# A change to a kernel

A Trainium2 kernel in Tile for eight cores. Each change is traced through the code before it is run; then its result is given, and at the end why.

## The reference

~~~python
import jax, jax.numpy as jnp
from jax import lax
import numpy as np
D_MODEL = 2048
BATCH = 1
SEQ = 512
DEPTH = 1
D_RWKV = D_MODEL // 2
D_POOL = D_MODEL - D_RWKV
HEAD_SIZE = 64
N_HEADS = D_RWKV // HEAD_SIZE
DECAY_LORA = 64
ICLR_LORA = 64
VRES_LORA = 32
POOL_WINDOWS = (2, 4, 8, 16)
N_POOL_GROUPS = len(POOL_WINDOWS)
POOL_GROUP_DIM = D_POOL // N_POOL_GROUPS
D_PLE = 256
N_SHIFT = 3 * D_RWKV + DECAY_LORA + ICLR_LORA
N_IN = N_SHIFT + D_RWKV + 2 * D_POOL
RMS_EPS = 1e-6
GN_EPS = 64e-5
KK_EPS = 1e-12
kernel_name = "hybrid_rwkv7_multiscale_pool_trunk"
def rms_norm(x, g):
    xf = x.astype(jnp.float32)
    y = xf * lax.rsqrt(jnp.mean(xf * xf, axis=-1, keepdims=True) + RMS_EPS)
    return (y * g.astype(jnp.float32)).astype(x.dtype)
def token_shift(s):
    return jnp.pad(s, ((0, 0), (1, 0), (0, 0)))[:, :-1]
def wkv7_scan(r, w, k, v, kk, a):
    B, T, H, N = r.shape
    def step(S, inp):
        r_t, w_t, k_t, v_t, kk_t, a_t = inp
        sa = jnp.einsum('bhvk,bhk->bhv', S, -kk_t)
        S = (S * w_t[:, :, None, :]
             + sa[..., None] * (kk_t * a_t)[:, :, None, :]
             + v_t[..., None] * k_t[:, :, None, :])
        y_t = jnp.einsum('bhvk,bhk->bhv', S, r_t)
        return S, y_t
    xs = tuple(jnp.moveaxis(t, 1, 0) for t in (r, w, k, v, kk, a))
    S0 = jnp.zeros((B, H, N, N), jnp.float32)
    _, ys = lax.scan(step, S0, xs)
    return jnp.moveaxis(ys, 0, 1)
def head_group_norm(y, w, b):
    B, T, H, N = y.shape
    mean = jnp.mean(y, axis=-1, keepdims=True)
    var = jnp.mean(jnp.square(y - mean), axis=-1, keepdims=True)
    yn = (y - mean) * lax.rsqrt(var + GN_EPS)
    return yn.reshape(B, T, H * N) * w.astype(jnp.float32) + b.astype(jnp.float32)
def causal_multiscale_pool(u):
    B, T, _ = u.shape
    ug = u.astype(jnp.float32).reshape(B, T, N_POOL_GROUPS, POOL_GROUP_DIM)
    c = jnp.cumsum(ug, axis=1)
    pos = jnp.arange(1, T + 1, dtype=jnp.float32)
    means = []
    for g, win in enumerate(POOL_WINDOWS):
        cg = c[:, :, g]
        prev = jnp.pad(cg, ((0, 0), (win, 0), (0, 0)))[:, :T]
        cnt = jnp.minimum(pos, jnp.float32(win))
        means.append((cg - prev) / cnt[None, :, None])
    mean = jnp.stack(means, axis=2)
    return mean - ug
def setup_float32(seed: int = 0) -> dict:
    key = jax.random.key(0)
    ks = jax.random.split(key, 24)
    f32 = jnp.float32
    nrm = lambda k, s, sc: jax.random.normal(k, s, f32) * sc
    L = DEPTH
    return {
        "x": nrm(ks[0], (BATCH, SEQ, D_MODEL), 1.0),
        "p": nrm(ks[1], (DEPTH, BATCH, SEQ, D_PLE), 1.0),
        "norm_g": 1.0 + nrm(ks[2], (L, D_MODEL), 0.02),
        "w_in": nrm(ks[3], (L, D_MODEL, N_IN), D_MODEL ** -0.5),
        "mu": jax.random.uniform(ks[4], (L, N_SHIFT), f32),
        "w0": jax.random.uniform(ks[5], (L, D_RWKV), f32, minval=-6.0, maxval=1.0),
        "w_up": nrm(ks[6], (L, DECAY_LORA, D_RWKV), 0.1 * DECAY_LORA ** -0.5),
        "a0": nrm(ks[7], (L, D_RWKV), 0.1),
        "a_up": nrm(ks[8], (L, ICLR_LORA, D_RWKV), 0.1 * ICLR_LORA ** -0.5),
        "v0": nrm(ks[9], (L - 1, D_RWKV), 0.1),
        "v_down": nrm(ks[10], (L - 1, D_RWKV, VRES_LORA), D_RWKV ** -0.5),
        "v_up": nrm(ks[11], (L - 1, VRES_LORA, D_RWKV), 0.5 * VRES_LORA ** -0.5),
        "k_k": 0.85 + nrm(ks[12], (L, D_RWKV), 0.02),
        "k_a": 1.0 + nrm(ks[13], (L, D_RWKV), 0.02),
        "r_k": nrm(ks[14], (L, N_HEADS, HEAD_SIZE), 0.1),
        "ln_w": 1.0 + nrm(ks[15], (L, D_RWKV), 0.02),
        "ln_b": nrm(ks[16], (L, D_RWKV), 0.01),
        "w_pool": nrm(ks[17], (L, N_POOL_GROUPS, POOL_GROUP_DIM, POOL_GROUP_DIM), POOL_GROUP_DIM ** -0.5),
        "pool_scale": 0.5 + nrm(ks[18], (L, D_POOL), 0.05),
        "w_out": nrm(ks[19], (L, D_MODEL, D_MODEL), D_MODEL ** -0.5),
        "w_ple": nrm(ks[20], (L, D_PLE, D_MODEL), D_PLE ** -0.5),
        "w_pg": nrm(ks[21], (L, D_MODEL, D_MODEL), D_MODEL ** -0.5),
        "b_pg": nrm(ks[22], (L, D_MODEL), 0.01),
        "final_g": 1.0 + nrm(ks[23], (D_MODEL,), 0.02),
    }
def reference_float32(x, p, norm_g, w_in, mu, w0, w_up, a0, a_up, v0, v_down, v_up, k_k, k_a, r_k,
              ln_w, ln_b, w_pool, pool_scale, w_out, w_ple, w_pg, b_pg, final_g):
    B, T, _ = x.shape
    dt = x.dtype
    f32 = jnp.float32
    v_first = None
    o1 = D_RWKV
    o2 = 2 * D_RWKV
    o3 = 3 * D_RWKV
    o4 = o3 + DECAY_LORA
    for i in range(DEPTH):
        h = rms_norm(x, norm_g[i])
        z = jnp.einsum('btd,dn->btn', h, w_in[i])
        zs = z[..., :N_SHIFT]
        g_rwkv = z[..., N_SHIFT:N_SHIFT + D_RWKV]
        u = z[..., N_SHIFT + D_RWKV:N_SHIFT + D_RWKV + D_POOL]
        g_pool = z[..., N_SHIFT + D_RWKV + D_POOL:]
        zs = zs + (token_shift(zs) - zs) * mu[i]
        r = zs[..., :o1]
        k = zs[..., o1:o2]
        v = zs[..., o2:o3]
        wd = zs[..., o3:o4]
        ad = zs[..., o4:]
        w_loglog = -jax.nn.softplus(-(w0[i] + jnp.tanh(wd) @ w_up[i])) - 0.5
        decay = jnp.exp(-jnp.exp(w_loglog.astype(f32)))
        a = jax.nn.sigmoid(a0[i] + ad @ a_up[i])
        if i == 0:
            v_first = v
        else:
            nu = jax.nn.sigmoid(v0[i - 1] + (v @ v_down[i - 1]) @ v_up[i - 1])
            v = v + (v_first - v) * nu
        kk = (k * k_k[i]).astype(f32).reshape(B, T, N_HEADS, HEAD_SIZE)
        kk = kk / jnp.maximum(jnp.linalg.norm(kk, axis=-1, keepdims=True), KK_EPS)
        k = k * (1.0 + (a - 1.0) * k_a[i])
        rh = r.astype(f32).reshape(B, T, N_HEADS, HEAD_SIZE)
        kh = k.astype(f32).reshape(B, T, N_HEADS, HEAD_SIZE)
        vh = v.astype(f32).reshape(B, T, N_HEADS, HEAD_SIZE)
        ah = a.astype(f32).reshape(B, T, N_HEADS, HEAD_SIZE)
        wh = decay.reshape(B, T, N_HEADS, HEAD_SIZE)
        y = wkv7_scan(rh, wh, kh, vh, kk, ah)
        y = head_group_norm(y, ln_w[i], ln_b[i])
        bonus = jnp.sum(rh * kh * r_k[i].astype(f32), axis=-1, keepdims=True) * vh
        y_rwkv = (y + bonus.reshape(B, T, D_RWKV)).astype(dt) * jax.nn.silu(g_rwkv)
        d = causal_multiscale_pool(u).astype(dt)
        y_pool = jnp.einsum('btgc,gcd->btgd', d, w_pool[i]).reshape(B, T, D_POOL)
        y_pool = y_pool * pool_scale[i] * jax.nn.silu(g_pool)
        y_mix = jnp.concatenate([y_rwkv, y_pool], axis=-1)
        x = x + jnp.einsum('btc,cd->btd', y_mix, w_out[i])
        gate = jax.nn.sigmoid(jnp.einsum('btd,de->bte', x, w_pg[i]) + b_pg[i])
        x = x + gate * jnp.einsum('btq,qd->btd', p[i], w_ple[i])
    return rms_norm(x, final_g)
_drawn_inputs = setup_float32
def setup_float32(seed=0):
    import zlib
    import numpy as np
    out = dict(_drawn_inputs(seed))
    spreads = {}
    factors = {'norm_g': 3.573,
     'w_up': 52.104,
     'a0': 3.607,
     'a_up': 3.809,
     'k_k': 200.0,
     'k_a': 7.509,
     'ln_w': 64.0,
     'ln_b': 200.0,
     'pool_scale': 21.985,
     'b_pg': 200.0,
     'final_g': 23.773,
     'p': 8.0,
     'w_ple': 8.0,
     'w_pg': 8.0}
    for name, (base, spread) in spreads.items():
        noise = np.random.default_rng([zlib.crc32(name.encode()), seed]).standard_normal(out[name].shape)
        drawn = base * np.exp(spread * noise) if base else spread * noise
        out[name] = __import__('jax').numpy.asarray(drawn.astype(out[name].dtype))
    for name, factor in factors.items():
        out[name] = (out[name] * factor).astype(out[name].dtype)
    return out
def setup_inputs():
    return {k: jnp.asarray(v).astype(jnp.bfloat16) for k, v in setup_float32(0).items()}
def reference(**inputs):
    out = reference_float32(**{k: v.astype(jnp.float32) for k, v in inputs.items()})
    return jax.tree.map(lambda v: v.astype(jnp.bfloat16), out)
~~~

## The kernel

This version passes the check below. Parts that the changes do not touch are left out, as marked.

~~~python
import math
import ml_dtypes
import numpy as np
import concourse.bass as bass
from concourse import mybir
BF = mybir.dt.bfloat16
F32 = mybir.dt.float32
ACT = mybir.ActivationFunctionType
ALU = mybir.AluOpType
C8 = ("core_a", "core_b", "hbm")
SYNC = mybir.DependencyInfo(mybir.DependencyClass.Sync, mybir.DependencyReason.DATA)
def input_shard_spec():
# ... lines 13 to 33 left out
def _consts():
    i = np.arange(128)
    row, col = i[:, None], i[None, :]
# ... lines 37 to 44 left out
    for s in LEVELS:
        m = (row // (2 * s) == col // (2 * s)) & ((row // s) % 2 == 1) & ((col // s) % 2 == 0)
        parts["h%d" % s] = (m | (row == col)).astype(np.float32)
    parts["ones64"] = same.astype(np.float32) / 64.0
    for w in range(4):
        k = np.arange(128)[:, None]
        parts["sel%d" % w] = ((k < 16) & (k % 8 == 2 * w + col // 64)).astype(np.float32)
    parts["center"] = parts["ident"] - same.astype(np.float32) / 64.0
# ... lines 53 to 70 left out
def kernel(tc, ins, outs):
    nc = tc.nc
    V, S, G, P, Y = nc.vector, nc.scalar, nc.gpsimd, nc.tensor, nc.sync
    off, cst_np = _consts()
    ncst = cst_np.shape[1]
    cst_d = nc.inline_tensor(cst_np)
    band_d = nc.inline_tensor(_bands())
    out = outs[0]
    w_in = ins["w_in"][0].rearrange("(a p) n -> p a n", p=128)
    CS = 0.5 * math.exp(-0.5)
    with tc.sbuf_pool(name="sb", bufs=1) as sb, tc.sbuf_pool(name="wk", bufs=2) as wk, tc.psum_pool(
        name="ps", bufs=1
    ) as ps:
        def T(shape, dt, name):
            return sb.tile(shape, dt, name=name)
        def zt(name):
            return ps.tile([128, 512], F32, name=name, tag="z", bufs=2)
        def trt(name):
            return ps.tile([128, 1024], BF, name=name, tag="z", bufs=2)
# ... lines 90 to 96 stand in the diff
        yd = T([128, 18 * 512], BF, "yd")
        ygp = yd[:, 0:4096].rearrange("p (r t) -> p r t", r=8)
        dg = yd[:, 4096:].rearrange("p (r t) -> p r t", r=10)
        fing = yd[:, 0:8256].rearrange("p (w r f) -> p w r f", w=4, r=8)
        xg = hg[:].rearrange("p a t -> p (a t)").rearrange("p (w r a t) -> p w r a t", w=4, r=8, a=2)
# ... lines 102 to 108 stand in the diff
            def bcast(dst, src, **kw):
                sem = next(sem_iter)
                inc = cc.remote_dma_broadcast_einops(dst, src, remote_sem=sem, **kw)
                cc.wait_inc(sem, inc, acquire=[dst])
            order = tc.manual_schedule(engines={getattr(mybir.EngineType, e) for e in ("SP", "Pool", "PE")})
            order.__enter__()
# ... lines 115 to 124 stand in the diff
            def C(name, w=128):
                return cst[:, off[name] : off[name] + w]
            def wload(name, col, n=128, dep=None):
                w = sb.tile([128, 16, n], BF, name=name, tag="w", bufs=5)
                d = Y.dma_start(out=w[:], in_=w_in[:, :, bass.ds(col, n)])
                if dep is not None:
                    tc.add_manual_dep(d.ins, dep.ins.name, SYNC, reason="after h is ready")
                return w
            w_l = sb.tile([128, 16, 128], BF, name="w_l", tag="w", bufs=5)
            Y.dma_start(out=w_l[:], in_=w_in[:, :, 3072:3200])
            pid = Y.partition_id()
            pgrp = P.partition_id() >> 1
            prow = T([128, 128], BF, "prow")
            V.memset(prow[:], 0.0)
            Y.dma_start(
                out=prow[0:3, :], in_=ins["mu"][0, 0:3072].rearrange("(a n) -> a n", a=3)[:, bass.ds(pid * 128, 128)]
            )
            w_k = wload("w_k", pid * 128 + 1024)
            names = ["mu_r", "mu_k", "mu_v", "mu_l", "w0", "a0", "k_k", "k_a", "r_k", "ln_w", "ln_b", "pool_scale"]
            pi = {n: i for i, n in enumerate(names)}
            S.dma_start(out=prow[3:4, :], in_=ins["mu"][0:1, 3072:3200])
            for n in names[4:]:
                src = ins[n].rearrange("a b c -> a (b c)") if n == "r_k" else ins[n]
                (G if pi[n] < 9 else S).dma_start(out=prow[pi[n] : pi[n] + 1, :], in_=src[0:1, :])
# ... lines 149 to 160 stand in the diff
            gpp = bank[4][:].bitcast(BF)
# ... lines 162 to 188 stand in the diff
            wup = T([128, 128], BF, "wup")
            aup = T([128, 128], BF, "aup")
            V.memset(wup[64:128, :], 0.0)
            V.memset(aup[0:64, :], 0.0)
            S.dma_start(out=wup[0:64, :], in_=ins["w_up"][0])
            S.dma_start(out=aup[64:128, :], in_=ins["a_up"][0])
# ... lines 195 to 218 stand in the diff
            for kk in range(16):
                if kk == 15:
# ... lines 221 to 229 stand in the diff
            w_r = wload("w_r", pid * 128, 128, last)
            w_v = wload("w_v", pid * 128 + 2048, 128, last)
            Y.dma_start(out=cst[:, 384:], in_=cst_d[:, 384:])
# ... lines 233 to 235 left out
            def late(eng, dst, src):
                d = eng.dma_start(out=dst, in_=src)
                tc.add_manual_dep(d.ins, last.ins.name, SYNC, reason="after h is ready")
            band = T([128, 3, 128], BF, "band")
            late(Y, band[:].rearrange("p a b -> p (a b)"), band_d[bass.ds((pid >> 1) * 128, 128), :])
            wpl = T([128, 2, 128], BF, "wpl")
            late(Y, wpl[:], ins["w_pool"][0, 0].rearrange("(a p) n -> p a n", p=128))
            wo = T([128, 16, 256], BF, "wo")
            late(Y, wo[:], ins["w_out"][0].rearrange("(a p) n -> p a n", p=128))
            wple = T([128, 2, 256], BF, "wple")
            late(Y, wple[:], ins["w_ple"][0].rearrange("(a p) n -> p a n", p=128))
            bpg = T([128, 256], BF, "bpg")
            G.memset(bpg[:], 0.0)
            late(Y, bpg[0:1, :], ins["b_pg"][0:1, :])
            fgb = T([128, 256], BF, "fgb")
            late(Y, fgb[:], ins["final_g"][:].unsqueeze(0).broadcast_to([128, 256]))
            wpg = T([128, 16, 256], BF, "wpg")
            late(Y, wpg[:], ins["w_pg"][0].rearrange("(a p) n -> p a n", p=128))
            xT = T([128, 8, 2, 64], BF, "xT")
            S.copy(out=xT[:].rearrange("p (a j) b t -> p j b a t", a=2)[:, :, 0].rearrange("p j a t -> p j a t"),
                   in_=xp.rearrange("p (j b a t) -> p j b a t", j=4, b=2, a=2)[:, :, 0])
            S.copy(out=xT[:].rearrange("p (a j) b t -> p j b a t", a=2)[:, :, 1],
                   in_=xp.rearrange("p (j b a t) -> p j b a t", j=4, b=2, a=2)[:, :, 1])
            lnb = T([128, 1], F32, "lnb")
            G.memset(lnb[:], 8.0 * math.log(2.0))
            lblo = T([128, 1], BF, "lblo")
            G.memset(lblo[:], 0.0)
            smask = T([128, 8, 64], BF, "smask")
            G.memset(smask[:], 1.0)
            G.memset(smask[:, :, 0:1], 0.0)
            eP = T([128, 8, 65], F32, "eP")
            G.memset(eP[:, :, 0:1], 1.0)
            ar = T([128, 4, 2, 2, 128], BF, "ar")
            G.memset(ar[:], 0.0)
            b_tc = T([128, 4, 2, 128], BF, "b_tc")
            k_tc = T([128, 4, 2, 128], BF, "k_tc")
            G.memset(b_tc[:], 0.0)
            G.memset(k_tc[:], 0.0)
            wz = T([128, 4, 4, 64], BF, "wz")
            G.memset(wz[:], 0.0)
            Qp = T([128, 4, 3, 64], BF, "Qp")
            G.memset(Qp[:], 0.0)
            ST = T([128, 8, 128], BF, "ST")
            G.memset(ST[:, 0], 0.0)
            def zmm(acc, w, low=False, hooks={}):
                for kk in range(16):
                    if kk in hooks:
                        hooks[kk]()
                    if low and kk == 15:
                        for k0 in range(16):
                            P.matmul(
                                acc[:, 0:1], lhsT=w[:, KT[k0], :], rhs=hlg[:, 0, k0 : k0 + 1], start=False, stop=False
# ... lines 288 to 310 stand in the diff
            rkb = T([128, 128], BF, "rkb")
            def col(n):
                return pc[:, pi[n] : pi[n] + 1]
            def params():
                pp = bank[4][:].bitcast(BF)
                P.transpose(pp[:, 0:128], prow[:], C("ident"))
                V.tensor_copy(out=pc[:, 0:12], in_=pp[:, 0:12])
                V.tensor_scalar(out=pd[:, 0:4], in0=pc[:, 0:4], scalar1=-1.0, scalar2=1.0, op0=ALU.mult, op1=ALU.add)
                V.tensor_scalar(out=pd[:, 4:6], in0=pc[:, 4:6], scalar1=0.5, scalar2=None, op0=ALU.mult)
                V.tensor_scalar(out=pd[:, 6:7], in0=col("k_a"), scalar1=0.5, scalar2=None, op0=ALU.mult)
                V.tensor_scalar(out=pd[:, 7:8], in0=col("k_a"), scalar1=-0.5, scalar2=1.0, op0=ALU.mult, op1=ALU.add)
                V.tensor_scalar(out=pd[:, 8:9], in0=col("pool_scale"), scalar1=0.5, scalar2=None, op0=ALU.mult)
# ... lines 323 to 340 stand in the diff
                out=lt1[:, 1:512], in0=lzf[:, 0:511], scalar=pc[:, 3:4], in1=lt0[:, 1:512], op0=ALU.mult, op1=ALU.add
            )
            lb = T([128, 512], BF, "lb")
# ... lines 344 to 351 stand in the diff
            pw = bank[1]
            P.matmul(pw[:], lhsT=wup[:], rhs=lb[:], start=True, stop=True)
# ... lines 354 to 360 stand in the diff
            S.activation(out=sqk[:], in_=k_s[:], func=ACT.Square, scale=col("k_k"))
            ssk = bank[0]
            for w in range(4):
                P.matmul(
                    ssk[:, 2 * w : 2 * w + 2], lhsT=sqk[:, w * 128 : (w + 1) * 128], rhs=C("ones")[:, 0::64],
                    start=True, stop=True,
# ... lines 367 to 373 stand in the diff
            tha = T([128, 512], BF, "tha")
            S.activation(out=tha[:], in_=pa[:], func=ACT.Tanh, scale=0.5, bias=pd[:, 5:6])
            V.tensor_scalar(out=th[:], in0=th[:], scalar1=1.0, scalar2=None, op0=ALU.add)
            sc = wk.tile([128, 512], F32, name="sc", tag="th")
            V.tensor_tensor_scan(
                out=sc[:], data0=smask[:].rearrange("p c t -> p (c t)"), data1=th[:], initial=0.0,
                op0=ALU.mult, op1=ALU.add,
            )
            ff = T([128, 512], BF, "ff")
            S.activation(out=ff[:], in_=tha[:], func=ACT.Identity, scale=pd[:, 6:7], bias=pd[:, 7:8])
            km = T([128, 512], BF, "km")
            G.tensor_tensor(out=km[:], in0=k_s[:], in1=ff[:], op=ALU.mult)
            rhl = T([128, 16], BF, "rhl")
            rhT = T([16, 128], BF, "rhT")
            rn = bank[0]
            def norms():
                V.tensor_copy(out=rhl[:, 0:8], in_=rnt[:])
                V.tensor_tensor(out=rhl[:, 8:16], in0=rnt[:], in1=rhl[:, 0:8], op=ALU.subtract)
                rhp = bank[5][:].bitcast(BF)
                P.transpose(rhp[0:16, 0:128], rhl[:], C("ident"))
                V.tensor_copy(out=rhT[:], in_=rhp[0:16, 0:128])
            def spread():
                for w in range(4):
                    P.matmul(
# ... lines 398 to 404 stand in the diff
            eN = T([128, 512], F32, "eN")
            S.activation(out=eN[:], in_=sc[:], func=ACT.Exp, scale=CS)
            S.activation(out=eP[:, :, 1:65], in_=sc3, func=ACT.Exp, scale=-CS)
            kt_ = T([128, 512], BF, "kt_")
            G.tensor_tensor(out=kt_[:], in0=km[:], in1=eN[:], op=ALU.mult)
            aa = T([128, 512], BF, "aa")
            V.tensor_scalar(out=aa[:], in0=tha[:], scalar1=0.5, scalar2=0.5, op0=ALU.mult, op1=ALU.add)
            kkn = T([128, 512], BF, "kkn")
            V.scalar_tensor_tensor(out=kkn[:], in0=k_s[:], scalar=col("k_k"), in1=rn[:], op0=ALU.mult, op1=ALU.mult)
            b1 = T([128, 512], BF, "b1")
            V.tensor_tensor(out=b1[:], in0=kkn[:], in1=aa[:], op=ALU.mult)
            bt = T([128, 512], BF, "bt")
            V.tensor_tensor(out=bt[:], in0=b1[:], in1=eN[:], op=ALU.mult)
            al = T([128, 8, 64], BF, "al")
# ... lines 419 to 435 stand in the diff
            rkm = T([128, 512], BF, "rkm")
            G.tensor_tensor(out=rkm[:], in0=r_s[:], in1=km[:], op=ALU.mult)
            early.__exit__(None, None, None)
            pT = T([128, 2, 64], BF, "pT")
            ptp = bank[4][:].bitcast(BF)
            P.transpose(ptp[:, 0:128], ph[:], C("ident"))
            S.copy(out=pT[:].rearrange("p a t -> p (a t)"), in_=ptp[:, 0:128])
# ... lines 443 to 450 stand in the diff
            wp = T([128, 4, 2, 64], BF, "wp")
            alf = al[:].rearrange("p c t -> p (c t)")
            tp4, tp5 = bank[4][:].bitcast(BF), bank[5][:].bitcast(BF)
            for src, tp in ((alf, tp4[:, 0:512]), (bt, tp4[:, 512:1024]), (kt_, tp5[:, 0:512])):
                for w in range(4):
                    P.transpose(tp[:, w * 128 : (w + 1) * 128], src[:, w * 128 : (w + 1) * 128], C("ident"))
            S.copy(out=al_tb[:, :, :, 0, :], in_=tp4[:, 0:512].rearrange("p (w h f) -> p w h f", w=4, h=2))
            def pairm(n):
                return C(n).unsqueeze(1).broadcast_to([128, 2, 128])
            def two(t):
                return t.rearrange("p (h t) -> p h t", h=2)
            def hx(h, o=0):
                return slice(o + h * 128, o + (h + 1) * 128)
# ... lines 464 to 471 left out
            def gram(w, a):
                ws = slice(w * 128, (w + 1) * 128)
                g_ = bank[w] if a == 0 else zt("g_")
                for i, src in enumerate((bt, kt_)):
                    for h in range(2):
                        P.matmul(g_[:, hx(h, 256 * i)], lhsT=src[:, ws], rhs=ar[:, w, h, a], start=True, stop=True)
# ... lines 478 to 482 left out
                if a == 0:
                    V.tensor_tensor(out=R1[:, w], in0=R1[:, w], in1=pairm("ident"), op=ALU.add)
# ... lines 485 to 487 left out
            def first(w):
                xt_, av = bank[w][:, 0:128].bitcast(BF), bank[w][:, 256:384]
                for h in range(2):
                    P.transpose(xt_[:, hx(h)], Z[:, w, h], C("ident"))
# ... lines 492 to 521 left out
            def ops_m(w):
                for c in range(2):
                    o_ = bank[w][:, hx(c, 256)]
# ... lines 525 to 553 left out
            def y_norm(w):
# ... lines 555 to 558 left out
                for h in range(2):
                    o_ = yps[:, h * 64 : h * 64 + 64]
                    P.matmul(o_, lhsT=qb[:, w, h], rhs=ut[:, w, h], start=False, stop=False)
                    P.matmul(o_, lhsT=qk[:, w, h], rhs=vt[:, w, h], start=False, stop=False)
# ... lines 563 to 566 left out
                sqy = wk.tile([128, 128], BF, name="sqy", tag="sqy")
                ssy = wk.tile([128, 2], F32, name="ssy", tag="ssy")
                for h in range(2):
                    hs = slice(h * 64, h * 64 + 64)
                    S.activation(
                        out=sqy[:, hs], in_=yps[:, hs], func=ACT.Square, scale=0.125, accum_out=ssy[:, h : h + 1]
                    )
                V.tensor_scalar(out=ssy[:], in0=ssy[:], scalar1=64e-5, scalar2=None, op0=ALU.add)
                G.tensor_tensor(out=ssy[:], in0=ssy[:], in1=mhalf8[:, 0:2], op=ALU.pow)
                yn = wk.tile([128, 128], BF, name="yn", tag="yn")
                V.tensor_tensor(
                    out=yn[:].rearrange("p (h v) -> p h v", h=2), in0=yps.rearrange("p (h v) -> p h v", h=2),
                    in1=ssy[:].unsqueeze(2).broadcast_to([128, 2, 64]), op=ALU.mult,
# ... lines 580 to 582 left out
            def y_send(w):
                ws = slice(w * 128, (w + 1) * 128)
                ytp = bank[w][:, 256:512].bitcast(BF)
                P.transpose(ytp[:, 0:128], yns[w][:], C("ident"))
                rg = wk.tile([128, 128], F32, name="rg", tag="rg")
                V.scalar_tensor_tensor(
                    out=rg[:], in0=ytp[:, 0:128], scalar=col("ln_w"), in1=bv[:, ws], op0=ALU.mult, op1=ALU.add
# ... lines 590 to 593 left out
                bcast(ygr[:, w], yrm[:, ws], repeat="R p t -> S p R t")
            sg2 = []
            def fillers():
                utm = T([128, 4, 128], BF, "utm")
                zu = zt("zu")
                for w in range(4):
                    for kk in range(16):
                        P.matmul(
                            zu[:, w * 128 : (w + 1) * 128], lhsT=hg[:, kk, w * 128 : (w + 1) * 128],
                            rhs=w_u[:, KT[kk], :], start=(kk == 0), stop=(kk == 15),
# ... lines 604 to 613 stand in the diff
                    yield
                    if kk == 5:
                        dT = T([128, 512], BF, "dT")
                        dp = zt("dp")
                        for w in range(4):
                            o_ = dp[:, w * 128 : (w + 1) * 128]
                            P.matmul(o_, lhsT=utm[:, w, :], rhs=band[:, min(w, 1), :], start=True, stop=(w == 0))
                            if w:
                                P.matmul(o_, lhsT=utm[:, w - 1, :], rhs=band[:, 2, :], start=False, stop=True)
                        S.copy(out=dT[:], in_=dp[:])
                        bcast(dg[:, 0:8, :], dT[:], repeat="R p t -> S p R t")
                        yield
                sp2 = gate(zgp, "sp2")
                zg = zt("zg")
# ... lines 628 to 646 stand in the diff
                        w = 2 * w2 + q
                        for a in range(2):
                            P.matmul(
                                pps[:, q * 256 : (q + 1) * 256], lhsT=pTg[:, a, w * 128 : (w + 1) * 128],
                                rhs=wple[:, a, :], start=(a == 0), stop=(a == 1),
                            )
                        yield
                    S.mul(out=ple[:, 2 * w2 : 2 * w2 + 2, :].rearrange("p a b -> p (a b)"), in_=pps[:], mul=0.5)
                for ct in range(2):
                    acc = zt("oacc")
                    for k in range(8):
                        P.matmul(
                            acc[:], lhsT=wo[:, 8 + k, ct * 128 : ct * 128 + 128], rhs=ygp[:, k, :],
                            start=(k == 0), stop=(k == 7),
                        )
                        yield
                    V.tensor_tensor(out=xpool[:, ct, :], in0=acc[:], in1=xo[:, ct, :], op=ALU.add)
# ... lines 664 to 666 left out
            def fill(n):
                for _ in range(n):
# ... lines 669 to 671 left out
            def out_rwkv(w):
                acc = bank[w][:, 0:256]
                for ct in range(2):
                    for k in range(8):
                        P.matmul(
                            acc[:, ct * 128 : ct * 128 + 128], lhsT=wo[:, k, ct * 128 : ct * 128 + 128],
                            rhs=ygr[:, w, k, :], start=(k == 0), stop=(k == 7),
                        )
                V.tensor_tensor(
                    out=xn[:, w], in0=acc[:, 0:256].rearrange("p (c t) -> p c t", c=2),
# ... lines 682 to 687 stand in the diff
                S.copy(out=xtm[:, w, :], in_=xtp[:, 0:256])
            fof = T([128, 4, 129], F32, "fof")
            fo = fof[:].rearrange("p w f -> p (w f)").bitcast(BF).rearrange("p (w f) -> p w f", w=4)
            ssf = yd[:, 0:8256].bitcast(F32).rearrange("p (w r f) -> p w r f", w=4, r=8)
            def gate_ple(w):
                acc = bank[w][:, 256:512]
                a_ = acc[:, 0:256]
                P.matmul(a_, lhsT=C("row0"), rhs=bpg[:], start=True, stop=False)
                for kt in range(16):
                    P.matmul(a_, lhsT=xg[:, w, kt // 2, kt % 2, :], rhs=wpg[:, kt, :], start=False, stop=(kt == 15))
                gt = wk.tile([128, 256], F32, name="gt", tag="gt")
                S.activation(out=gt[:], in_=a_, func=ACT.Tanh, scale=0.5)
                V.scalar_tensor_tensor(
                    out=gt[:], in0=gt[:], scalar=1.0, in1=ple[:, w, :], op0=ALU.add, op1=ALU.mult
                )
                V.tensor_tensor(out=gt[:], in0=gt[:], in1=xtm[:, w, :], op=ALU.add)
                jk = wk.tile([128, 256], BF, name="jk", tag="jk")
                S.activation(out=jk[:], in_=gt[:], func=ACT.Square, accum_out=fof[:, w, 128:129])
                V.tensor_tensor(out=fo[:, w, 0:256], in0=gt[:], in1=fgb[:], op=ALU.mult)
                bcast(ssf[:, w], fof[:, w], repeat="R p f -> S p R f")
            def finish(w):
                st = wk.tile([128, 1], F32, name="st", tag="st")
                V.tensor_reduce(out=st[:], in_=ssf[:, w, :, 128], axis=mybir.AxisListType.X, op=ALU.add)
                V.tensor_scalar(out=st[:], in0=st[:], scalar1=1.0 / 2048, scalar2=1e-6, op0=ALU.mult, op1=ALU.add)
                G.tensor_tensor(out=st[:], in0=st[:], in1=mhalf8[:, 0:1], op=ALU.pow)
                fw = fing[:, w, :, 0:256]
                V.tensor_scalar(out=fw, in0=fw, scalar1=st[:], scalar2=None, op0=ALU.mult)
                (Y if w % 2 == 0 else S).dma_start(
                    out=out[0, w * 128 : (w + 1) * 128, :].rearrange("t (r f) -> t r f", r=8), in_=fw
# ... lines 717 to 722 stand in the diff
                P.matmul(
                    vp[:, w * 128 : (w + 1) * 128], lhsT=v_s[:, w * 128 : (w + 1) * 128], rhs=C("center"),
                    start=True, stop=True,
                )
            S.copy(out=vt[:], in_=vp[:].rearrange("p (w h f) -> p w h f", w=4, h=2))
# ... lines 728 to 730 left out
            for dst, tp in ((b_tc, tp4[:, 512:1024]), (k_tc, tp5[:, 0:512])):
                for c in range(2):
                    cs = slice(c * 64, c * 64 + 64)
                    S.copy(out=dst[cs, :, c, :], in_=tp[cs].rearrange("p (w f) -> p w f", w=4))
            bon = zt("bon")
# ... lines 736 to 742 stand in the diff
            V.tensor_copy(out=d0[0:1, :], in_=rk0[0:1, 0:2])
            fill(3)
            for i, s in enumerate(LEVELS):
# ... lines 746 to 774 left out
                    y_send(c // 2 - 2)
            y_send(2)
            fill(4)
# ... lines 778 to 793 stand in the diff
~~~

## The check

Each version is built for the chip and then run in the instruction-level simulator with its race detector on. The run must end, and the outputs must be finite and agree with the reference within bounds. A version can fail by a data race, a semaphore race, a deadlock, NaN or inf, wrong values, a read of memory that it has not written, or a refusal by the build. The simulator fills memory that was never written with NaN and refuses most reads of bytes that still belong to an earlier tile. Tile gives a tile its slot at its first write; tiles of one tag take their slots in the order in which the code first writes them, while other ready work may be reordered; a deadlock over slots is found when the kernel is built.

## Change 1, to the kernel above

~~~diff
--- before.py
+++ after.py
@@ -90,7 +90,6 @@
         bank = [ps.tile([128, 512], F32, name="bank%d" % w) for w in range(6)]
         hg = T([128, 16, 512], BF, "hg")
         lzg = T([128, 8, 64], F32, "lzg")
-        rsg = T([128, 8, 64], F32, "rsg")
         pTg = T([128, 2, 512], BF, "pTg")
         xo = T([128, 2, 512], BF, "xo")
         ygr = T([128, 4, 8, 128], BF, "ygr")
@@ -102,7 +101,7 @@
         hlg = T([128, 8, 16], BF, "hlg")
         with tc.collective(
             replica_groups=[list(range(8))],
-            shared_outs=[t[:] for t in (hg, lzg, rsg, pTg, xo, ygr, yd, hlg)],
+            shared_outs=[t[:] for t in (hg, lzg, pTg, xo, ygr, yd, hlg)],
             sems=24,
         ) as cc:
             sem_iter = iter(cc.sems)
@@ -115,10 +114,10 @@
             early = tc.manual_schedule(engines={getattr(mybir.EngineType, e) for e in ("DVE", "Activation")})
             early.__enter__()
             xh = T([128, 1024], BF, "xh")
-            for a in range(2):
-                Y.dma_start(out=xh[a * 64 : (a + 1) * 64, :], in_=ins["x"][0, :, a * 1024 : (a + 1) * 1024])
+            Y.dma_start(out=xh[0:64, :], in_=ins["x"][0, :, 0:1024])
+            S.dma_start(out=xh[64:128, :], in_=ins["x"][0, :, 1024:2048])
             cst = T([128, ncst], BF, "cst")
-            S.dma_start(out=cst[:, :384], in_=cst_d[:, :384])
+            Y.dma_start(out=cst[:, :384], in_=cst_d[:, :384])
             gbr = T([128, 128], BF, "gbr")
             V.memset(gbr[:], 0.0)
             S.dma_start(out=gbr[0:16, :], in_=ins["norm_g"][0].rearrange("(k p) -> k p", p=128))
@@ -149,12 +148,8 @@
             mhalf8 = T([128, 8], F32, "mhalf8")
             mhalf = mhalf8[:, 0:4]
             G.memset(mhalf8[:], -0.5)
-            onesf = T([128, 128], F32, "onesf")
-            G.memset(onesf[:], 1.0)
             pairf = T([128, 128], F32, "pairf")
             V.tensor_copy(out=pairf[:], in_=C("pair"))
-            e0f = T([128, 1], F32, "e0f")
-            V.tensor_copy(out=e0f[:], in_=C("ident", 1))
             hsel = T([128, 2], F32, "hsel")
             V.tensor_copy(out=hsel[:], in_=C("ones")[:, 0::64])
             KT = [(kk // 2) + 8 * (kk % 2) for kk in range(16)]
@@ -162,27 +157,6 @@
             P.transpose(gpp[:, 0:128], gbr[:], C("ident"))
             g0 = T([128, 16], F32, "g0")
             V.tensor_copy(out=g0[:].rearrange("p (j a) -> p a j", a=2), in_=gpp[:, 0:16].rearrange("p (a j) -> p a j", a=2))
-            hT = T([128, 16, 64], BF, "hT")
-            xp = bank[0][:].bitcast(BF)
-            for j in range(8):
-                P.transpose(xp[:, j * 128 : (j + 1) * 128], xh[:, j * 128 : (j + 1) * 128], C("ident"))
-            xp3 = xp.rearrange("p (k t) -> p k t", t=64)
-            for i in range(4):
-                ks = slice(4 * i, 4 * i + 4)
-                V.tensor_tensor(
-                    out=hT[:, ks, :], in0=xp3[:, ks, :], in1=g0[:, ks].unsqueeze(2).broadcast_to([128, 4, 64]),
-                    op=ALU.mult,
-                )
-                if i % 2:
-                    ks = slice(4 * i - 4, 4 * i + 4)
-                    bcast(
-                        hg[:, ks, :].rearrange("p k (r t) -> p k r t", r=8), hT[:, ks, :], repeat="R p k t -> S p k R t"
-                    )
-            def warm(n):
-                for _ in range(n):
-                    P.matmul(
-                        bank[3][:], lhsT=C("ident"), rhs=hT[:, 0:8, :].rearrange("p k t -> p (k t)"), start=True, stop=True
-                    )
             sqj = wk.tile([128, 1024], BF, name="sqj", tag="th")
             ssx = T([128, 2], F32, "ssx")
             S.activation(out=sqj[:], in_=xh[:], func=ACT.Square, accum_out=ssx[:, 0:1])
@@ -195,24 +169,46 @@
             ph = T([128, 128], BF, "ph")
             for a in range(2):
                 S.dma_start(out=ph[a * 64 : (a + 1) * 64, :], in_=ins["p"][0, 0, :, a * 128 : (a + 1) * 128])
-            warm(2)
+            def warm(n):
+                for _ in range(n):
+                    P.matmul(bank[3][:, 0:384], lhsT=C("ident"), rhs=cst[:, 0:384], start=True, stop=True)
+            warm(5)
             sst = bank[4]
             P.matmul(sst[:, 0:1], lhsT=pairf[:], rhs=ssx[:, 0:1], start=True, stop=True)
+            warm(5)
             rs = T([128, 1], F32, "rs")
             V.tensor_scalar(out=rs[:], in0=sst[:, 0:1], scalar1=1.0 / 2048, scalar2=1e-6, op0=ALU.mult, op1=ALU.add)
             G.tensor_tensor(out=rs[:], in0=rs[:], in1=mhalf8[:, 0:1], op=ALU.pow)
-            rsd = T([128, 64], F32, "rsd")
-            V.tensor_scalar(out=rsd[:], in0=C("ident", 64), scalar1=rs[:], scalar2=None, op0=ALU.mult)
-            warm(4)
-            rsp = bank[4]
-            P.matmul(rsp[:, 0:64], lhsT=onesf[:], rhs=rsd[:], start=True, stop=True)
-            rso = T([128, 64], F32, "rso")
-            V.tensor_copy(out=rso[:], in_=rsp[:, 0:64])
-            bcast(rsg[:], rso[:], repeat="R p t -> S p R t")
-            rsf = rsg[:].rearrange("p r t -> p (r t)")
+            rdh = T([128, 128], BF, "rdh")
+            rdl = T([128, 128], BF, "rdl")
+            V.tensor_scalar(out=rdh[:], in0=C("ident"), scalar1=rs[:], scalar2=None, op0=ALU.mult)
+            V.scalar_tensor_tensor(
+                out=rdl[:], in0=C("ident"), scalar=rs[:], in1=rdh[:], op0=ALU.mult, op1=ALU.subtract
+            )
+            hT = T([128, 16, 64], BF, "hT")
             h0 = T([128, 16], F32, "h0")
+            for i in range(4):
+                hp = bank[i // 2][:, (i % 2) * 256 : (i % 2) * 256 + 256]
+                for j in range(2):
+                    xb, o_ = xh[:, (2 * i + j) * 128 : (2 * i + j + 1) * 128], hp[:, j * 128 : (j + 1) * 128]
+                    P.matmul(o_, lhsT=xb, rhs=rdh[:], start=True, stop=False)
+                    P.matmul(o_, lhsT=xb, rhs=rdl[:], start=False, stop=True)
+                ks = slice(4 * i, 4 * i + 4)
+                V.tensor_tensor(
+                    out=hT[:, ks, :], in0=hp.rearrange("p (k t) -> p k t", k=4),
+                    in1=g0[:, ks].unsqueeze(2).broadcast_to([128, 4, 64]), op=ALU.mult,
+                )
+                if i % 2:
+                    ks = slice(4 * i - 4, 4 * i + 4)
+                    bcast(
+                        hg[:, ks, :].rearrange("p k (r t) -> p k r t", r=8), hT[:, ks, :], repeat="R p k t -> S p k R t"
+                    )
             h0lo = T([128, 16], BF, "h0lo")
-            V.tensor_tensor(out=h0[:], in0=xp3[:, :, 0], in1=g0[:], op=ALU.mult)
+            for b in range(2):
+                ks = slice(8 * b, 8 * b + 8)
+                V.tensor_tensor(
+                    out=h0[:, ks], in0=bank[b][:].rearrange("p (k t) -> p k t", k=8)[:, :, 0], in1=g0[:, ks], op=ALU.mult
+                )
             V.tensor_tensor(out=h0lo[:], in0=h0[:], in1=hT[:, :, 0], op=ALU.subtract)
             bcast(hlg[:], h0lo[:], repeat="R p k -> S p R k")
             lz = bank[5]
@@ -221,9 +217,12 @@
                     for k0 in range(16):
                         P.matmul(lz[:, 0:1], lhsT=w_l[:, KT[k0], :], rhs=h0lo[:, k0 : k0 + 1], start=False, stop=False)
                 P.matmul(lz[:, 0:64], lhsT=w_l[:, KT[kk], :], rhs=hT[:, kk, :], start=(kk == 0), stop=(kk == 15))
+            xp = bank[2][:].bitcast(BF)
+            for j in range(8):
+                P.transpose(xp[:, j * 128 : (j + 1) * 128], xh[:, j * 128 : (j + 1) * 128], C("ident"))
             warm(5)
             lzs = T([128, 64], F32, "lzs")
-            V.tensor_tensor(out=lzs[:], in0=lz[:, 0:64], in1=rso[:], op=ALU.mult)
+            V.tensor_copy(out=lzs[:], in_=lz[:, 0:64])
             bcast(lzg[:], lzs[:], repeat="R p t -> S p R t")
             sent = T([128, 1], F32, "sent")
             last = G.memset(sent[:], 0.0)
@@ -288,23 +287,20 @@
                             )
                     P.matmul(acc[:], lhsT=w[:, KT[kk], :], rhs=hg[:, kk, :], start=(kk == 0), stop=(kk == 15))
             def shift(acc, mi, name):
-                zz = wk.tile([128, 513], F32, name="zz_" + name, tag="zz")
                 t1 = wk.tile([128, 512], F32, name="t1_" + name, tag="t1")
                 o = T([128, 512], BF, name)
-                V.memset(zz[:, 0:1], 0.0)
-                V.tensor_tensor(out=zz[:, 1:513], in0=acc, in1=rsf, op=ALU.mult)
-                S.activation(out=t1[:], in_=zz[:, 1:513], func=ACT.Copy, scale=pd[:, mi : mi + 1])
+                S.activation(out=t1[:], in_=acc, func=ACT.Copy, scale=pd[:, mi : mi + 1])
+                V.tensor_copy(out=o[:, 0:1], in_=t1[:, 0:1])
                 V.scalar_tensor_tensor(
-                    out=o[:], in0=zz[:, 0:512], scalar=pc[:, mi : mi + 1], in1=t1[:], op0=ALU.mult, op1=ALU.add
+                    out=o[:, 1:512], in0=acc[:, 0:511], scalar=pc[:, mi : mi + 1], in1=t1[:, 1:512],
+                    op0=ALU.mult, op1=ALU.add,
                 )
                 return o, t1
             def gate(acc, name):
-                zz = wk.tile([128, 513], F32, name="zz_" + name, tag="zz")
-                V.tensor_tensor(out=zz[:, 0:512], in0=acc[:], in1=rsf, op=ALU.mult)
                 th_ = wk.tile([128, 512], F32, name="th_" + name, tag="th")
-                S.activation(out=th_[:], in_=zz[:, 0:512], func=ACT.Tanh, scale=0.5)
+                S.activation(out=th_[:], in_=acc[:], func=ACT.Tanh, scale=0.5)
                 o = T([128, 512], F32, name)
-                V.scalar_tensor_tensor(out=o[:], in0=th_[:], scalar=1.0, in1=zz[:, 0:512], op0=ALU.add, op1=ALU.mult)
+                V.scalar_tensor_tensor(out=o[:], in0=th_[:], scalar=1.0, in1=acc[:], op0=ALU.add, op1=ALU.mult)
                 return o
             pc = T([128, 16], F32, "pc")
             pd = T([128, 16], F32, "pd")
@@ -323,18 +319,12 @@
                 V.tensor_scalar(out=rkb[:], in0=C("ones"), scalar1=col("r_k"), scalar2=None, op0=ALU.mult)
             zk = zt("zk")
             zmm(zk, w_k, True, {8: params})
-            rcp = bank[4][:, 256:260]
-            for w in range(4):
-                P.matmul(rcp[:, w : w + 1], lhsT=rsf[:, w * 128 : (w + 1) * 128], rhs=e0f[:], start=True, stop=True)
-            rsc = T([128, 4], F32, "rsc")
+            warm(5)
             lzf = lzg[:].rearrange("p r t -> p (r t)")
             lt0 = wk.tile([128, 512], F32, name="lt0", tag="th")
             S.activation(out=lt0[:], in_=lzf, func=ACT.Copy, scale=pd[:, 3:4])
-            zz = wk.tile([128, 513], F32, name="zz_k", tag="zz")
-            V.memset(zz[:, 0:1], 0.0)
-            V.tensor_tensor(out=zz[:, 1:513], in0=zk[:], in1=rsf, op=ALU.mult)
             t1 = wk.tile([128, 512], F32, name="t1_k", tag="t1")
-            S.activation(out=t1[:], in_=zz[:, 1:513], func=ACT.Copy, scale=pd[:, 1:2])
+            S.activation(out=t1[:], in_=zk[:], func=ACT.Copy, scale=pd[:, 1:2])
             lt1 = wk.tile([128, 512], F32, name="lt1", tag="th")
             V.tensor_copy(out=lt1[:, 0:1], in_=lt0[:, 0:1])
             V.scalar_tensor_tensor(
@@ -344,8 +334,9 @@
             S.activation(out=lb[0:64, :], in_=lt1[0:64, :], func=ACT.Tanh)
             V.tensor_copy(out=lb[64:128, :], in_=lt1[64:128, :])
             k_s = T([128, 512], BF, "k_s")
+            V.tensor_copy(out=k_s[:, 0:1], in_=t1[:, 0:1])
             V.scalar_tensor_tensor(
-                out=k_s[:], in0=zz[:, 0:512], scalar=pc[:, 1:2], in1=t1[:], op0=ALU.mult, op1=ALU.add
+                out=k_s[:, 1:512], in0=zk[:, 0:511], scalar=pc[:, 1:2], in1=t1[:, 1:512], op0=ALU.mult, op1=ALU.add
             )
             k0f = T([128, 1], F32, "k0f")
             V.tensor_copy(out=k0f[:], in_=t1[:, 0:1])
@@ -354,7 +345,7 @@
             pa = bank[2]
             P.matmul(pa[:], lhsT=aup[:], rhs=lb[:], start=True, stop=True)
             V.tensor_tensor(out=lblo[64:128, :], in0=lt1[64:128, 0:1], in1=lb[64:128, 0:1], op=ALU.subtract)
-            pa0 = bank[3]
+            pa0 = bank[4]
             P.matmul(pa0[:, 0:1], lhsT=aup[:], rhs=lb[:, 0:1], start=True, stop=False)
             P.matmul(pa0[:, 0:1], lhsT=aup[:], rhs=lblo[:], start=False, stop=True)
             sqk = T([128, 512], BF, "sqk")
@@ -367,7 +358,7 @@
                 )
             rnt = T([128, 8], F32, "rnt")
             V.tensor_scalar(out=rnt[:], in0=ssk[:, 0:8], scalar1=1e-24, scalar2=None, op0=ALU.max)
-            V.tensor_copy(out=rsc[:], in_=rcp)
+            warm(5)
             G.tensor_tensor(out=rnt[:], in0=rnt[:], in1=mhalf8[:], op=ALU.pow)
             th = wk.tile([128, 512], F32, name="th", tag="th")
             S.activation(out=th[:], in_=pw[:], func=ACT.Tanh, scale=0.5, bias=pd[:, 4:5])
@@ -398,7 +389,7 @@
                         rn[:, w * 128 : (w + 1) * 128], lhsT=C("sel%d" % w)[0:16, :], rhs=rhT[:], start=True, stop=True
                     )
             zr = zt("zr")
-            zmm(zr, w_r, True, {6: norms, 12: spread})
+            zmm(zr, w_r, True, {4: norms, 8: spread})
             f0 = T([128, 1], F32, "f0")
             S.activation(out=f0[:], in_=pa0[:, 0:1], func=ACT.Tanh, scale=0.5, bias=pd[:, 5:6])
             sc3 = sc[:].rearrange("p (c t) -> p c t", c=8)
@@ -419,17 +410,15 @@
             V.tensor_tensor(
                 out=al[:], in0=kkn[:].rearrange("p (c t) -> p c t", c=8), in1=eP[:, :, 0:64], op=ALU.mult
             )
-            for h in range(2):
-                hs = slice(h * 64, h * 64 + 64)
-                V.tensor_copy(out=ar[hs, :, h, 0, :], in_=al[hs].rearrange("p (w c) t -> p w (c t)", w=4))
+            V.tensor_copy(out=ar[0:64, :, 0, 0, :], in_=al[0:64].rearrange("p (w c) t -> p w (c t)", w=4))
+            S.copy(out=ar[64:128, :, 1, 0, :], in_=al[64:128].rearrange("p (w c) t -> p w (c t)", w=4))
             r_s, t1 = shift(zr[:], 0, "r_s")
             rt = T([128, 8, 64], BF, "rt")
             V.tensor_tensor(
                 out=rt[:], in0=r_s[:].rearrange("p (c t) -> p c t", c=8), in1=eP[:, :, 1:65], op=ALU.mult
             )
-            for h in range(2):
-                hs = slice(h * 64, h * 64 + 64)
-                V.tensor_copy(out=ar[hs, :, h, 1, :], in_=rt[hs].rearrange("p (w c) t -> p w (c t)", w=4))
+            V.tensor_copy(out=ar[0:64, :, 0, 1, :], in_=rt[0:64].rearrange("p (w c) t -> p w (c t)", w=4))
+            S.copy(out=ar[64:128, :, 1, 1, :], in_=rt[64:128].rearrange("p (w c) t -> p w (c t)", w=4))
             V.tensor_scalar(out=f0[:], in0=f0[:], scalar1=pd[:, 6:7], scalar2=pd[:, 7:8], op0=ALU.mult, op1=ALU.add)
             V.tensor_scalar(out=f0[:], in0=f0[:], scalar1=k0f[:], scalar2=None, op0=ALU.mult)
             V.tensor_tensor(out=f0[:], in0=t1[:, 0:1], in1=f0[:], op=ALU.mult)
@@ -443,8 +432,8 @@
             bcast(xo[:].rearrange("p a (r t) -> p a r t", r=8), xT[:], rearrange="R p S a t -> S p a R t")
             bcast(pTg[:].rearrange("p a (r t) -> p a r t", r=8), pT[:], repeat="R p a t -> S p a R t")
             zv = zt("zv")
-            zmm(zv, w_v)
-            v_s, t1 = shift(zv[:], 2, "v_s")
+            for kk in range(10):
+                P.matmul(zv[:], lhsT=w_v[:, KT[kk], :], rhs=hg[:, kk, :], start=(kk == 0), stop=False)
             al_tb = T([128, 4, 2, 2, 64], BF, "al_tb")
             vt = T([128, 4, 2, 64], BF, "vt")
             ut = T([128, 4, 2, 64], BF, "ut")
@@ -604,10 +593,7 @@
                         )
                         if kk % 4 == 3:
                             yield
-                for w in range(4):
-                    S.activation(
-                        out=utm[:, w, :], in_=zu[:, w * 128 : (w + 1) * 128], func=ACT.Copy, scale=rsc[:, w : w + 1]
-                    )
+                S.copy(out=utm[:].rearrange("p a b -> p (a b)"), in_=zu[:])
                 zgp = zt("zgp")
                 for kk in range(16):
                     P.matmul(zgp[:], lhsT=w_gp[:, KT[kk], :], rhs=hg[:, kk, :], start=(kk == 0), stop=(kk == 15))
@@ -628,19 +614,20 @@
                 for kk in range(16):
                     P.matmul(zg[:], lhsT=w_g[:, KT[kk], :], rhs=hg[:, kk, :], start=(kk == 0), stop=(kk == 15))
                     yield
+                    if kk == 8:
+                        yp = zt("yp")
+                        for ct in range(2):
+                            P.matmul(
+                                yp[:], lhsT=wpl[:, ct, :], rhs=dg[:, bass.ds(pgrp * 2 + ct, 1), :].rearrange("p a t -> p (a t)"),
+                                start=(ct == 0), stop=(ct == 1),
+                            )
+                        yield
+                        ypm = T([128, 512], BF, "ypm")
+                        V.scalar_tensor_tensor(
+                            out=ypm[:], in0=yp[:], scalar=pd[:, 8:9], in1=sp2[:], op0=ALU.mult, op1=ALU.mult
+                        )
+                        bcast(ygp, ypm[:], repeat="R p t -> S p R t")
                 sg2.append(gate(zg, "sg2"))
-                yp = zt("yp")
-                for ct in range(2):
-                    P.matmul(
-                        yp[:], lhsT=wpl[:, ct, :], rhs=dg[:, bass.ds(pgrp * 2 + ct, 1), :].rearrange("p a t -> p (a t)"),
-                        start=(ct == 0), stop=(ct == 1),
-                    )
-                yield
-                ypm = T([128, 512], BF, "ypm")
-                V.scalar_tensor_tensor(
-                    out=ypm[:], in0=yp[:], scalar=pd[:, 8:9], in1=sp2[:], op0=ALU.mult, op1=ALU.mult
-                )
-                bcast(ygp, ypm[:], repeat="R p t -> S p R t")
                 for w2 in range(2):
                     pps = zt("pps")
                     for q in range(2):
@@ -682,6 +669,7 @@
                     in1=xpool[:, :, w * 128 : (w + 1) * 128], op=ALU.add,
                 )
                 bcast(xg[:, w], xn[:, w], repeat="R p a t -> S p R a t")
+            def own(w):
                 xtp = trt("xtp")
                 for ct in range(2):
                     P.transpose(xtp[:, ct * 128 : (ct + 1) * 128], xn[:, w, ct, :], C("ident"))
@@ -717,6 +705,9 @@
                 )
             for w in range(4):
                 gram(w, 0)
+            for kk in range(10, 16):
+                P.matmul(zv[:], lhsT=w_v[:, KT[kk], :], rhs=hg[:, kk, :], start=False, stop=(kk == 15))
+            v_s, t1 = shift(zv[:], 2, "v_s")
             fill(8)
             vp = zt("vp")
             for w in range(4):
@@ -736,7 +727,7 @@
             P.matmul(bon[:], lhsT=rkb[:], rhs=rkm[:], start=True, stop=True)
             bv = T([128, 512], F32, "bv")
             V.tensor_tensor(out=bv[:], in0=bon[:], in1=v_s[:], op=ALU.mult)
-            V.tensor_scalar(out=bv[:], in0=bv[:], scalar1=col("ln_b"), scalar2=None, op0=ALU.add)
+            G.tensor_scalar(out=bv[:], in0=bv[:], scalar1=col("ln_b"), scalar2=None, op0=ALU.add)
             rk0 = bank[4]
             P.matmul(rk0[0:1, 0:2], lhsT=f0[:], rhs=hsel[:], start=True, stop=True)
             d0 = T([128, 2], F32, "d0")
@@ -778,16 +769,16 @@
             y_send(3)
             for _ in work:
                 pass
-            out_rwkv(0)
-            out_rwkv(1)
-            out_rwkv(2)
+            for w in range(4):
+                out_rwkv(w)
+            for w in range(4):
+                own(w)
             gate_ple(0)
-            out_rwkv(3)
             gate_ple(1)
+            gate_ple(2)
             finish(0)
-            gate_ple(2)
+            gate_ple(3)
             finish(1)
-            gate_ple(3)
             finish(2)
             finish(3)
             order.__exit__(None, None, None)
~~~

### Trace

**Step 1. Hunks in order.**
- `rsg` leaves SBUF and `shared_outs`; one broadcast goes with it.
- The second half of `xh` loads on the Activation queue, and `cst[:, :384]` on SP.
- `onesf` and `e0f` go. The old transposes into bank 0, the old `hT`, its broadcasts and the old `warm` move or change.
- New `warm` writes `bank[3][:, 0:384]`. New `rdh`, `rdl` (bf16 128x128) scale x by matmul into banks 0 and 1. `h0` reads those banks.
- `xp` transposes go to bank 2, and `lzs` becomes a copy.
- `shift`, `gate` and the k path read PSUM directly; tag `zz` goes. `rsc` and `rcp` go.
- `pa0` moves from bank 3 to bank 4. Hooks move to 4 and 8. Half of the `ar` copies go to ScalarE.
- `zv` is split into kk 0..9 and 10..15, around the first grams.
- `utm` is a plain copy. `yp` and `ygp` move inside the `zg` loop at kk 8.
- `own(w)` is split from `out_rwkv`. The `bv` add goes to GpSimd. The tail is reordered.

**Step 2. Loads, space, names.** `warm` needs `cst[:, 0:384]`, written by `Y.dma_start(out=cst[:, :384]...)` ahead of it. Both halves of `xh` are written before the Square. `rdh` and `rdl` add 512 B per partition together, while `rsg`, `rso`, `onesf` and two `zz` slots release more, so space shrinks. No printed line still names `rsf`, `rsc`, `rso`, `e0f` or `onesf`; the left-out lines cannot be checked.

**Step 3. Is h right?** `sst` sums the squares of partitions p and its pair, so `rs[p]` fits both halves of token p mod 64. For block 0, `lhsT=xb` and `rhs=rdh` give out[f, p] = xh[p, f]·rs[p], and `rdl` adds the rounding remainder of rs. Column p = a·64+t becomes k = 2j+a, the same index that `xp3` had, so `g0[:, ks]` and `KT` still match. For i = 3, blocks 6 and 7 land in bank 1 columns 256..511, k = 12..15. The sizes hold. Every consumer of the old unscaled h (`lzs`, `shift`, `gate`, the k path, `utm`) dropped its factor in the same change.

**Step 4. Written bits in banks 0 and 1.** Each 128-column group runs start, then accumulate, before the next group starts. The Trainium skill's PSUM page says that `first_mm` clears bits over the bank but leaves data; earlier groups are finished, so they keep their values. VectorE reads of i = 0 beside PE writes of i = 1 touch one tensor, where same-bank pairs are serialized. `h0` reads both banks before `ssk` (bank 0) and `pw` (bank 1) write in code order. Closed.

**Step 5. Banks 2, 3, 4.** `xp` in bank 2 is read by the two `xT` copies, traced before `pa` is written there, so the write waits. `warm` overwrites bank 3 repeatedly, which would have destroyed `pa0`; `pa0 = bank[4]` takes it away. Does anything write bank 4 between `pa0` and `f0`? `params` is a hook in the earlier `zmm(zk...)`; `norms` uses bank 5 and `spread` bank 0; `ptp` comes after `f0`. Nothing overlaps.

**Step 6. First column of the shift.** Old code had 0·mu + (1−mu)·z at token 0. Now `V.tensor_copy(out=o[:, 0:1], in_=t1[:, 0:1])` gives that, and tokens 1..511 take `acc[:, 0:511]` with `t1[:, 1:512]`. `k_s` follows the same form. Each instruction has one tensor from PSUM (`acc`) and one from SBUF (`t1` or `th_`), within the PSUM page's limit of one PSUM tensor input.

**Step 7. In-order queues in the early part.** PE reaches the scaled transposes after `rs`, which needs `sst`, already issued. Pool runs the pow before the `hg` broadcasts, in code order. ScalarE's `ar[64:128]` copy waits for `al`, which VectorE makes from `rn`; `spread` at kk 8 of `zr` produces it after `norms` at kk 4. None of these waits for the later `zr` shift. No cycle.

**Step 8. Tag z, two slots.** `zr` and `zv` hold both while the grams run; `gram(w, 0)` uses `bank[w]`, so no third tile is asked for there. Then kk 10..15 continue with `start=False` in `zv`'s own bank, untouched by the grams. `zu` takes the slot of `zr`, whose shift is done; `vp` takes that of `zv`, after `shift(zv[:], 2, "v_s")`.

At kk 8 of `zg`, `yp` is the second tile. After its `yield` the main code may ask for a third while `zg` is unfinished. `yp`'s reader needs only `yp`, `sp2` and `pd[:, 8:9]`, on VectorE, whose manual order ended at `early.__exit__`, so that slot can be released. Would a fixed rotation instead demand `zg`'s slot? Allocation is from free slots; `vp` and then `bon` already pass through one slot while `zu` is open after `fill(8)`. No deadlock shows.

**Step 9. Can remote xg overwrite hg too early?** `xg` is a view of `hg`. Formerly `ygp` was sent after all `zg` matmuls, so its arrival proved that the peer had finished with `hg`. Now `bcast(ygp...)` leaves at kk 8 with kk 9..15 still to read `hg`. What remains? `out_rwkv(w)` reads `ygr[:, w]` from all eight cores, sent by `y_send`. The gate `sg2` comes from the full `zg` group (`stop=(kk == 15)`), and the reference multiplies y_rwkv by that gate before w_out. The multiply lies in left-out lines of `y_send`, the only place visible between `rg` and `yrm`. With it, a peer's `ygr` proves its `zg` done, and `xg` follows that.

**Step 10. Other overlay: yd.** `ssf` overlays `ygp` and part of `dg`. `gate_ple(w)` needs `xg[:, w]` from all cores, and each `xn` needs `xpool`, which follows that core's reads of `ygp`; its `dg` reads precede its own `ygp` send. The four `out_rwkv` calls coming first does not weaken this.

**Step 11. Generator count.** `sg2.append` formerly ran on the next step after 16+17+16 = 49 yields; the added inner yield makes it 50. Is `sg2` filled before the first `y_send`? The `fill` counts inside the levels and chunk loop are left out. This stays open by one yield.

**Step 12. Tail and bv.** `own` reads `xn`, written by `out_rwkv`, and fills `xtm` before `gate_ple`. Each `finish(w)` follows its `gate_ple(w)`. The GpSimd `bv` add has only SBUF operands. Twenty broadcasts use 20 of the 24 semaphores.

**Step 13. Weighing.** No fault is certain on the printed lines. The riskiest new access is the earlier `ygp` send, with `hg` still being read; `rhs=ygr[:, w, k, :]` in `out_rwkv`, through the `sg2` gate, closes it. The remaining doubt is the one-yield shift in hidden fills. The forecast is a pass.

Verdict before the run: it passes the check (chance of passing: 77 in 100).

### Result

The version passed the check.

## Why change 1 passed

A near version gave wrong values:

~~~text
AssertionError: relative error 2.586334e-02 > 2e-2
assert 0.025863339534112288 < 0.02
~~~

From that version to this one:

~~~diff
--- before.py
+++ after.py
@@ -346,5 +346,5 @@
             P.matmul(pa[:], lhsT=aup[:], rhs=lb[:], start=True, stop=True)
             V.tensor_tensor(out=lblo[64:128, :], in0=lt1[64:128, 0:1], in1=lb[64:128, 0:1], op=ALU.subtract)
-            pa0 = bank[3]
+            pa0 = bank[4]
             P.matmul(pa0[:, 0:1], lhsT=aup[:], rhs=lb[:, 0:1], start=True, stop=False)
             P.matmul(pa0[:, 0:1], lhsT=aup[:], rhs=lblo[:], start=False, stop=True)
~~~

The break that the near version shows is at `pa0`, the extra-precise first column of the a-gate. It is accumulated before `ssk`, yet `S.activation(out=f0[:], in_=pa0[:, 0:1], ...)` reads it only after `zmm(zr, w_r, True, {4: norms, 8: spread})`. Between the two, this change adds `warm(5)` after `rnt`, and each warm matmul overwrites `bank[3][:, 0:384]` with `start=True`.

`pa0 = bank[4]` keeps the value. After `pa0`, the next printed write of bank 4 is `ptp`, traced after `f0`; `params` used that bank earlier. The old `warm` also wrote bank 3, but every printed call came before `pa0`.

In the near version `pa0` is `bank[3]`. PE runs in code order, so the warm results, products of `C("ident")` with `cst`, replace column 0. `f0` then feeds `rk0` and `d0` with a finite, wrong token-0 term. Both uses are the same tile: the PE queue runs the warm matmuls after those of `pa0`, and Tile makes the ScalarE read wait for them, so neither a race nor NaN shows; only the comparison does: `relative error 2.586334e-02 > 2e-2`. The message names no line; the one differing line makes the cause certain, while how `d0` reaches the output is left out.

The deciding rule is from the code: a value kept in a bank must be read before the next matmul overwrites it. The PSUM page agrees that `first_mm` overwrites.

On a chip. No chip run of this version is shown, and a pass in the simulator leaves that open.

The trace in hindsight. Step 5 decided it: `warm` "would have destroyed `pa0`", and bank 4 has no write before `f0`. Recounted: 16+17+16 = 49 yields, now 50; broadcasts 2+1+1+1+1+1+1+4+4+4 = 20 of 24 semaphores; `rdh` and `rdl` 512 B.

Step 9 rested on the left-out multiply by `sg2` in `y_send`, step 11 on left-out `fill` counts, and step 8 partly on a view of slot allocation. The pass settles that the build found no slot deadlock, and for the simulator that no race was reported and that one more yield does no damage; it does not print the left-out lines. Step 13 ranked the `ygp` send above `pa0`, the place where the near version did fail.

To carry over. When a change adds dummy matmuls into a PSUM bank, list every value held in that bank from its last matmul to its last read, and check that no added call falls between; within one tile and from the same row tile, an overwrite by a finished group (`start=True, stop=True`) is ordered and shows only as wrong values.
